# A change to a kernel

A Trainium2 kernel in raw Bass. Each change is traced through the code before it is run; then its result is given, and at the end why.

## The inputs

From the reference program:

~~~python
D_MODEL = 1024
BATCH = 1
SEQ = 2048
DEPTH = 1
DEC_BATCH = 8
DEC_SEQ = 4
PAST_LEN = 16384
PAGE_SIZE = 128
W_A = D_MODEL // 2
HGRN_EXPAND = 128
H_A = W_A // HGRN_EXPAND
DK = HGRN_EXPAND
DV = W_A // H_A
CHUNK = 32
W_B = D_MODEL // 2
POOL_WINDOWS = (2, 4, 8, 16)
N_POOL_GROUPS = len(POOL_WINDOWS)
G_B = W_B // N_POOL_GROUPS
POOL_BUF = max(POOL_WINDOWS) - 1
D_IN = 4 * W_A + 2 * W_B + 2 * D_MODEL
EPS = 1e-6
kernel_name = 'hgrn2_pool_gated_hybrid_step'
_drawn_inputs = setup_inputs
def setup_inputs(seed: int = 0) -> dict:
    key = jax.random.key(seed)
    ks = jax.random.split(key, 14)
    nrm = lambda k, s: jax.random.normal(k, s, jnp.float32)
    return {
        'x_prompt': nrm(ks[0], (BATCH, SEQ, D_MODEL)),
        'x_sample': nrm(ks[1], (DEC_BATCH, DEC_SEQ, D_MODEL)),
        'state_hgrn': 0.5 * nrm(ks[2], (DEPTH, DEC_BATCH, H_A, DK, DV)),
        'state_pool': nrm(ks[3], (DEPTH, DEC_BATCH, POOL_BUF, W_B)),
        'norm_g': 1.0 + 0.02 * nrm(ks[4], (DEPTH, D_MODEL)),
        'w_in': nrm(ks[5], (DEPTH, D_MODEL, D_IN)) * D_MODEL ** -0.5,
        'lb_logits': 0.1 * nrm(ks[6], (DEPTH + 1, W_A)),
        'hgrn_norm_g': 1.0 + 0.02 * nrm(ks[7], (DEPTH, DV)),
        'w_proj_a': nrm(ks[8], (DEPTH, W_A, D_MODEL)) * W_A ** -0.5,
        'w_pool': nrm(ks[9], (DEPTH, N_POOL_GROUPS, G_B, G_B)) * G_B ** -0.5,
        'pool_scale': 1.0 + 0.1 * nrm(ks[10], (DEPTH, W_B)),
        'w_proj_b': nrm(ks[11], (DEPTH, W_B, D_MODEL)) * W_B ** -0.5,
        'w_out': nrm(ks[12], (DEPTH, D_MODEL, D_MODEL)) * D_MODEL ** -0.5,
        'final_norm_g': 1.0 + 0.02 * nrm(ks[13], (D_MODEL,)),
    }
def setup_inputs(seed=0):
    import zlib
    import numpy as np
    out = dict(_drawn_inputs(seed))
    spreads = {}
    factors = {}
    for name, (base, spread) in spreads.items():
        noise = np.random.default_rng([zlib.crc32(name.encode()), seed]).standard_normal(out[name].shape)
        drawn = base * np.exp(spread * noise) if base else spread * noise
        out[name] = __import__('jax').numpy.asarray(drawn.astype(out[name].dtype))
    for name, factor in factors.items():
        out[name] = (out[name] * factor).astype(out[name].dtype)
    return out
~~~

## The kernel

This version passes the check below. Parts that the changes do not touch are left out, as marked.

~~~python
from contextlib import ExitStack
import numpy as np
import concourse.bass as bass
from concourse import mybir
F32 = mybir.dt.float32
F32R = mybir.dt.float32r
U32 = mybir.dt.uint32
ALU = mybir.AluOpType
ACT = mybir.ActivationFunctionType
P = 128
D = 1024
KD = D // P
SEQ = 2048
NB, NT = 8, 4
SAMPLE = NB * NT
T = 416
TILES = (SEQ + SAMPLE) // T
H = 4
G = 4
CHUNK = 32
NC = T // CHUNK
PT = T - SAMPLE
BUF = 15
WINDOWS = (2, 4, 8, 16)
EPS = 1e-6
QSCALE = float(P) ** -0.5
RAW = 2
RING = 4
AHEAD = RING - 1
UNITS = [(kind, h) for h in range(H) for kind in "fqig"]
UNITS += [(kind, g) for g in range(G) for kind in "ub"]
UNITS += [("ma", 0), ("mb", 0)]
for _j in range(1, KD):
    UNITS += [("ma", _j), ("mb", _j), ("y", _j - 1)]
UNITS += [("y", KD - 1)]
UNITS += [("out", _j) for _j in range(KD)]
NU = len(UNITS)
SLOT = {u: s for s, u in enumerate(UNITS)}
ACCS = []
for _kind, _i in UNITS:
    ACCS += [("ya", _i), ("yb", _i)] if _kind == "y" else [(_kind, _i)]
NA = len(ACCS)
ACC = {a: n for n, a in enumerate(ACCS)}
NZ = 4
LAST_ACC = [ACC[("yb", i)] if kind == "y" else ACC[(kind, i)] for kind, i in UNITS]
MIX_SLOT = {22: 0, 23: 1, 25: 2, 26: 3}
XSQ_SLOT = {28 + 2 * k: k for k in range(KD)}
XNORM = 46
H_SLOT = {47 + k: k for k in range(KD)}
B4_USES, B5_USES = [], []
for _s in range(NU):
    for _h in range(H):
        if _s == 4 * _h + 12:
            B4_USES.append(("ssq", _h))
        if _s == 4 * _h + 6:
            B4_USES.append(("tk", _h))
            B5_USES.append(("tv", _h))
        if _s == 4 * _h + 7:
            B4_USES.append(("scores", _h))
        if _s == 4 * _h + 9:
            B5_USES.append(("o", _h))
    if _s == XNORM:
        B4_USES.append(("xssq", 0))
B5_USES.append(("yssq", 0))
C_NG, C_GN, C_PS, C_FG, C_LB = 0, 8, 9, 13, 21
C_N = 29
Y_ORDER = [k for _, k in sorted([(4 * h + 13, h) for h in range(H)]
                                + [(s + 0.5, 4 + g) for s, g in MIX_SLOT.items()])]
MASKS = 21
ZEROED = 6
LB_STEPS = 8
RC_FIRST = G + 1
def step_kernel(nc, xT, w_all, consts, w_pool, s_in, buf_in, yT, sp_out, pp_out, ss_out, ps_out):
    with ExitStack() as ctx:
        start = (int(nc.sbuf_base) + 63) // 64 * 64
        top = [start]
        def put(name, shape, dt=F32, at=None, parts=P):
            size = 4 * int(np.prod(shape))
            if at is None:
                at = top[0]
                top[0] += (size + 31) // 32 * 32
            return nc.alloc_sbuf_tensor_at(name, [parts, *shape], dt, offset=at)
        def region(size):
            at = top[0]
            top[0] += (size + 31) // 32 * 32
            return at
        B = 4 * T
        wraw = [put(f"wraw{i}", [D]) for i in range(RAW)]
        whi = [put(f"whi{i}", [D], F32R) for i in range(RING)]
        wlo = [put(f"wlo{i}", [D], F32R) for i in range(RING)]
        hhi = [put(f"hhi{k}", [T], F32R) for k in range(KD)]
        hlo = [put(f"hlo{k}", [T], F32R) for k in range(KD)]
        yhi = [put(f"yhi{k}", [T], F32R) for k in range(KD)]
        ylo = [put(f"ylo{k}", [T], F32R) for k in range(KD)]
        r1 = region(16 * B)
        mhi = [put(f"mhi{k}", [T], F32R, r1 + k * B) for k in range(KD)]
        mlo = [put(f"mlo{k}", [T], F32R, r1 + (KD + k) * B) for k in range(KD)]
        r2 = region(KD * B)
        xin = put("xin", [KD, T], F32, r2)
        own = region(2 * B)
        hg = [r1 + i * B for i in range(16)] + [r2 + i * B for i in range(8)] + [own, own + B]
        names = ["b", "d", "dl", "e1", "e2", "e4", "e30", "e31", "q20", "q21", "ga0", "ga1", "ga2", "os",
                 "osq", "rst", "og0", "og1", "sf0", "sf1", "qf0", "qf1", "kin0", "kin1", "vt", "logf"]
        buf = {n: put("h_" + n, [T], F32, at) for n, at in zip(names, hg)}
        sf = [buf["sf0"], buf["sf1"]]
        qf = [buf["qf0"], buf["qf1"]]
        kin = [buf["kin0"], buf["kin1"]]
        ga = [buf["ga0"], buf["ga1"], buf["ga2"]]
        e3 = [buf["e30"], buf["e31"]]
        q2 = [buf["q20"], buf["q21"]]
        og = [buf["og0"], buf["og1"]]
        vt, logf, bc, dd, dl = buf["vt"], buf["logf"], buf["b"], buf["d"], buf["dl"]
        e1, e2, e4 = buf["e1"], buf["e2"], buf["e4"]
        o_sb, osq, rst = buf["os"], buf["osq"], buf["rst"]
        r3 = region(10 * B + 128)
        gA = [put(f"gA{i}", [T], F32, r3 + a * B) for i, a in enumerate((0, 2, 4))]
        gB = [put(f"gB{i}", [T], F32, r3 + a * B) for i, a in enumerate((1, 3, 5))]
        mA = [put(f"mA{i}", [T], F32, r3 + (6 + i) * B) for i in range(2)]
        mB = [put(f"mB{i}", [T], F32, r3 + (8 + i) * B) for i in range(2)]
        s_all = put("s_all", [NC, P], F32, r3)
        bg_own = region(B)
        bg = [put("bg0", [T], F32, bg_own), put("bg1", [T], F32, r3 + 4 * B), put("bg2", [T], F32, r3 + 5 * B)]
        pa = put("pa", [BUF + T], F32, r3 + 6 * B)
        pb = put("pb", [BUF + T], F32, r3 + 6 * B + 1728)
        pooled = [put(f"pooled{i}", [T], F32, r3 + 6 * B + 3456 + i * B) for i in range(2)]
        h32 = [put(f"h32_{i}", [T], F32, r3 + (4 + i) * B) for i in range(2)]
# ... lines 127 to 143 left out
        EXT = BUF + T
# ... lines 145 to 163 left out
        Z = [ctx.enter_context(nc.psum_tensor(f"Z{i}", [P, 512], F32)) for i in range(NZ)]
        B4, B5, B6, B7 = [ctx.enter_context(nc.psum_tensor(f"B{i}", [P, 512], F32)) for i in range(4, 8)]
        def sem(name):
            return ctx.enter_context(nc.semaphore(name))
# ... lines 168 to 174 left out
        whi_made, sq_made, sg_made, sb_made = sem("whi_made"), sem("sq_made"), sem("sg_made"), sem("sb_made")
        logf_made, exp_made, osq_made, rst_made = sem("logf_made"), sem("exp_made"), sem("osq_made"), sem("rst_made")
        xsq_made, xrs_made, hhi_made = sem("xsq_made"), sem("xrs_made"), sem("hhi_made")
        yhi_made, mhi_made, ysq_made, yrs_made = sem("yhi_made"), sem("mhi_made"), sem("ysq_made"), sem("yrs_made")
        yln_made, lbe_made = sem("yln_made"), sem("lbe_made")
        wlo_made, kin_made, b_made, d_made = sem("wlo_made"), sem("kin_made"), sem("b_made"), sem("d_made")
        q_made, s_made, s0_copied, og_made = sem("q_made"), sem("s_made"), sem("s0_copied"), sem("og_made")
        t1_made, ylo_made, rc_used, pooled_made = sem("t1_made"), sem("ylo_made"), sem("rc_used"), sem("pooled_made")
        hist_kept, ybm_made, mul_made, mlo_made = sem("hist_kept"), sem("ybm_made"), sem("mul_made"), sem("mlo_made")
        h32_made, hlo_made, y_made, vms_made = sem("h32_made"), sem("hlo_made"), sem("y_made"), sem("vms_made")
# ... lines 185 to 188 left out
        z_read = [sem(f"z_read{i}") for i in range(NZ)]
        b4_read, b5_read = sem("b4_read"), sem("b5_read")
        def nth(t, per, i):
            return t * per + (i + 1)
        def acc_ready(t, kind, i):
            return nth(t, NA, ACC[(kind, i)])
        def z_bank(kind, i):
            return Z[ACC[(kind, i)] % NZ]
        def z_sem(kind, i):
            return z_read[ACC[(kind, i)] % NZ]
        def z_done(t, kind, i):
            return nth(t, NA // NZ, ACC[(kind, i)] // NZ)
        def b4_done(t, use, h):
            return nth(t, len(B4_USES), B4_USES.index((use, h))) + 1
        def b5_done(t, use, h):
            return nth(t, len(B5_USES), B5_USES.index((use, h)))
        def landed(t, n):
            return 16 * (t * (NU // RAW) + n // RAW + 1)
        def s_value(t, last, h, i):
            per = 20 if last else NC
            return t * (H * NC) + h * per + i + 1
        def win_value(t, last, g, level, sample=False):
            before = sum(range(1, g + 1)) * (2 if last else 1)
            return t * 10 + before + (2 * level + sample if last else level) + 1
        def pooled_value(t, last, g):
            return t * G + g + 1
        block = ctx.enter_context(nc.Block())
        @block.sync
        def _(sp):
# ... lines 218 to 223 left out
            def tile(t, last):
                for s in range(NU):
                    if s == 3 and last:
                        sp.wait_ge(y_stored, 16 * (TILES - 1))
                        for h in range(2):
                            sp.dma_start(s0[h][:], s_in[h]).then_inc(s0_landed[h], 16)
                    n = s + RAW
                    if n < NU or not last:
                        sp.wait_ge(wlo_made, nth(t, NU, s))
                        sp.dma_start(wraw[n % RAW][:], w_all[n % NU]).then_inc(w_landed[n % RAW], 16)
                    if s == 29 and not last:
                        sp.wait_ge(ylo_made, nth(t, 8, 7))
                        sp.dma_start(xin[:], xT[t + 1]).then_inc(xin_landed, 16)
                    if last and s in (13, 17, 21, 25):
                        h = (s - 13) // 4
                        sp.wait_ge(s_made, s_value(t, last, h, 19))
# ... lines 240 to 262 left out
        def _(pe):
            def three(out, parts, k_rhs, first, final):
                (wh, wl), (xh, xl) = parts, k_rhs
                pe.matmul(out, wh, xh, start=first, stop=False)
                pe.matmul(out, wh, xl, start=False, stop=False)
                return pe.matmul(out, wl, xh, start=False, stop=final)
            def xnorm_sum(value):
                pe.wait_ge(xacc_made, value * (KD - 1))
                pe.matmul(B4[:, 0:T], ones[:], xacc[:], start=True, stop=True).then_inc(xssq_done, 1)
            def small(t, last, s):
                for h in range(H):
# ... lines 274 to 278 left out
                    if s == base + 6:
                        pe.wait_ge(z_sem("i", h), z_done(t, "i", h))
                        pe.wait_ge(b5_read, b5_done(t, "tv", h) - 1)
                        transposes(B5, vt, tv_done)
                        pe.wait_ge(k_made, nth(t, 2 * H, 2 * h + 1))
# ... lines 284 to 319 left out
                if s in MIX_SLOT:
# ... lines 321 to 326 left out
                    pe.matmul((B6, B7)[g % 2][:, 0:T], wpl[:, g, :], pooled[g % 2][:], start=True,
                              stop=True).then_inc(mix_done, 1)
                if s == XNORM and not last:
                    pe.wait_ge(b4_read, b4_done(t, "xssq", 0) - 1)
                    xnorm_sum(t + 2)
            def transposes(bank, src, done):
                for g in range(3):
                    pe.transpose(bank[:, g * P:(g + 1) * P], src[:, g * P:(g + 1) * P], ident[:])
                pe.transpose(bank[0:SAMPLE, 3 * P:4 * P], src[:, PT:T], ident[:]).then_inc(done, 1)
            def group(g, bank):
                pe.matmul(bank[:], ktm[:, g, :], vbd[:, g], start=True, stop=True).then_inc(p_done, 1)
            def outputs(t, last, h):
                pe.wait_ge(b4_read, b4_done(t, "scores", h))
                pe.wait_ge(b5_read, b5_done(t, "o", h) - 1)
                for g in range(3):
                    c = slice(g * P, (g + 1) * P)
# ... lines 343 to 358 left out
                                       start=False, stop=(b == NB - 1), skip_group_check=True)
                mm.then_inc(o_done, 1)
            def product(t, s, acc, blocks):
                n = ACC[acc]
                pe.wait_ge(z_read[n % NZ], t * (NA // NZ) + n // NZ)
                out = Z[n % NZ][:, 0:T]
                for i, (k, hi, lo, ready, value) in enumerate(blocks):
                    if ready is not None:
                        pe.wait_ge(ready, value)
                    c = slice(k * P, (k + 1) * P)
                    mm = three(out, (whi[s % RING][:, c], wlo[s % RING][:, c]), (hi[:], lo[:]), i == 0,
                               i == len(blocks) - 1)
                mm.then_inc(acc_done, 1)
            def tile(t, last):
                for s, (kind, i) in enumerate(UNITS):
                    small(t, last, s)
                    pe.wait_ge(wlo_made, nth(t, NU, s))
                    if kind == "y":
                        def ready(k):
                            return (ylo_made, nth(t, 8, Y_ORDER.index(k))) if i == 0 else (None, None)
                        product(t, s, ("ya", i), [(k, yhi[k], ylo[k], *ready(k)) for k in range(4)])
                        product(t, s, ("yb", i), [(k, yhi[k], ylo[k], *ready(k)) for k in range(4, 8)])
                    elif kind == "out":
                        product(t, s, (kind, i), [
                            (k, mhi[k], mlo[k], *((mlo_made, nth(t, KD, k)) if i == 0 else (None, None)))
                            for k in range(KD)])
                    else:
                        product(t, s, (kind, i), [
                            (k, hhi[k], hlo[k], *((hlo_made, nth(t, KD, k)) if s == 0 else (None, None)))
                            for k in range(KD)])
                pe.wait_ge(yacc_made, nth(t, KD - 1, KD - 2))
                pe.wait_ge(b5_read, b5_done(t, "yssq", 0) - 1)
                pe.matmul(B5[:, 0:T], ones[:], yacc[:], start=True, stop=True).then_inc(yssq_done, 1)
            pe.wait_ge(masks, MASKS)
            pe.wait_ge(zeroed, ZEROED)
            pe.wait_ge(cst_landed, 32)
            xnorm_sum(1)
            tile(0, False)
            with pe.Fori(1, TILES - 1) as t:
                tile(t, False)
            tile(TILES - 1, True)
        @block.scalar
        def _(act):
            def split(t, s_or_n):
                n = s_or_n
                act.wait_ge(w_landed[n % RAW], landed(t, n))
                act.activation(whi[n % RING][:], wraw[n % RAW][:], ACT.Copy).then_inc(whi_made, 1)
            def x_square(value, k):
                if k == 0:
                    act.wait_ge(xin_landed, 16 * value)
                if k >= 3:
                    act.wait_ge(xacc_made, (value - 1) * (KD - 1) + k - 2)
                act.activation(xacc[:] if k == 0 else xsq[k % 2][:], xin[:, k, :],
                               ACT.Square).then_inc(xsq_made, 1)
            def x_norm(value):
                act.wait_ge(xssq_done, value)
                act.activation(xrs[:], B4[:, 0:T], ACT.Ln, bias=eps_t[:], scale=1.0 / D).then_inc(b4_read, 1)
            def x_norm_exp(value, b4_value):
                act.wait_ge(b4_read, b4_value)
                act.activation(xrs[:], xrs[:], ACT.Exp, scale=-0.5).then_inc(xrs_made, 1)
            def h_hi(value, k):
                act.wait_ge(h32_made, (value - 1) * KD + k + 1)
                act.activation(hhi[k][:], h32[k % 2][:], ACT.Copy).then_inc(hhi_made, 1)
            def sigmoid(t, kind, i, out, done):
                act.wait_ge(acc_done, acc_ready(t, kind, i))
                act.activation(out[:], z_bank(kind, i)[:, 0:T], ACT.Sigmoid).then_inc(done, 1)
            def decays(t, last, h):
                act.wait_ge(z_sem("f", h), z_done(t, "f", h))
                act.activation(logf[:], sf[h % 2][:], ACT.Ln, bias=lb0[:, h:h + 1],
                               scale=oml[:, h:h + 1]).then_inc(logf_made, 1)
                act.wait_ge(b_made, nth(t, H, h))
                act.activation(e3[h % 2][:], bc[:], ACT.Exp).then_inc(exp_made, 1)
                act.wait_ge(d_made, nth(t, 2 * H, 2 * h))
                act.activation(e1[:], dd[:], ACT.Exp).then_inc(exp_made, 1)
                act.activation(e2[:], dd[:], ACT.Exp, scale=-1.0).then_inc(exp_made, 1)
                act.wait_ge(d_made, nth(t, 2 * H, 2 * h + 1))
                act.activation(e4[:], dl[:], ACT.Exp).then_inc(exp_made, 1)
            def head_norm(t, h):
                act.wait_ge(ssq_done, nth(t, H, h))
                act.activation(rst[:], B4[:, 0:T], ACT.Ln, bias=eps_t[:], scale=1.0 / P).then_inc(b4_read, 1)
                act.wait_ge(b4_read, b4_done(t, "ssq", h))
                act.activation(rst[:], rst[:], ACT.Exp, scale=-0.5).then_inc(rst_made, 1)
            def tile(t, last):
                for s in range(NU):
                    if s + AHEAD < NU or not last:
                        act.wait_ge(acc_done, t * NA + (LAST_ACC[s - 1] + 1 if s else 0))
                        split(t, s + AHEAD)
                    for h in range(H):
                        if s == 4 * h + 1:
                            sigmoid(t, "f", h, sf[h % 2], z_sem("f", h))
                        if s == 4 * h + 2:
                            sigmoid(t, "q", h, qf[h % 2], sq_made)
                        if s == 4 * h + 3:
                            act.wait_ge(acc_done, acc_ready(t, "i", h))
                            act.activation(vt[:], z_bank("i", h)[:, 0:T], ACT.Copy).then_inc(z_sem("i", h), 1)
                        if s == 4 * h + 4:
                            sigmoid(t, "g", h, ga[h % 3], sg_made)
                            decays(t, last, h)
                        if s == 4 * h + 12:
                            head_norm(t, h)
                        if s == 4 * h + 6:
                            act.wait_ge(tv_done, nth(t, H, h))
                            act.activation(vtm[:, 0:3, :], B5[:, 0:3 * P].rearrange("p (g v) -> p g v", v=P), ACT.Copy)
                            act.activation(vtm[0:SAMPLE, 3, :], B5[0:SAMPLE, 3 * P:4 * P],
                                           ACT.Copy).then_inc(b5_read, 1)
                        if s == 4 * h + 9:
                            act.wait_ge(o_done, nth(t, H, h))
                            act.activation(osq[:], B5[:, 0:T], ACT.Square).then_inc(osq_made, 1)
                            act.activation(o_sb[:], B5[:, 0:T], ACT.Copy).then_inc(b5_read, 1)
                        if s == 4 * h + 13:
                            act.wait_ge(og_made, nth(t, H, h))
                            act.activation(yhi[h][:], og[h % 2][:], ACT.Copy).then_inc(yhi_made, 1)
                    for g in range(G):
                        if s == 17 + 2 * g:
                            act.wait_ge(acc_done, acc_ready(t, "u", g))
                            act.wait_ge(hist_kept, t * G)
                            z = z_bank("u", g)
                            if last:
                                act.activation(ext[:, g, BUF:BUF + PT], z[:, 0:PT], ACT.Copy)
                                act.activation(exts[:, g, :, BUF:BUF + NT],
                                               z[:, PT:T].rearrange("p (b n) -> p b n", n=NT),
                                               ACT.Copy).then_inc(z_sem("u", g), 1)
                            else:
                                act.activation(ext[:, g, BUF:EXT], z[:, 0:T], ACT.Copy).then_inc(z_sem("u", g), 1)
                        if s == 18 + 2 * g:
                            if g == 3:
                                act.wait_ge(ylo_made, nth(t, 8, Y_ORDER.index(4)))
                            sigmoid(t, "b", g, bg[g % 3], sb_made)
                    if s in MIX_SLOT:
                        g = MIX_SLOT[s]
                        act.wait_ge(ybm_made, nth(t, G, g))
                        act.activation(yhi[4 + g][:], bg[g % 3][:], ACT.Copy).then_inc(yhi_made, 1)
                    kind, j = UNITS[s - 1] if s else (None, 0)
                    if kind == "ma":
                        sigmoid(t, "ma", j, gA[j % 3], z_sem("ma", j))
                    if kind == "mb":
                        sigmoid(t, "mb", j, gB[j % 3], z_sem("mb", j))
                    if s in XSQ_SLOT and not last:
                        x_square(t + 2, XSQ_SLOT[s])
                    if s == XNORM and not last:
                        x_norm(t + 2)
                        x_norm_exp(t + 2, b4_done(t, "xssq", 0))
                    if kind == "y":
                        act.wait_ge(merged, nth(t, KD, j))
                        act.activation(mhi[j][:], mA[j % 2][:], ACT.Copy).then_inc(mhi_made, 1)
                    if s in H_SLOT and not last:
                        h_hi(t + 2, H_SLOT[s])
                    if kind == "out":
                        y_square(t, j)
                y_square(t, KD - 1)
                act.wait_ge(yssq_done, t + 1)
                act.activation(yrs[:], B5[:, 0:T], ACT.Ln, bias=eps_t[:], scale=1.0 / D).then_inc(b5_read, 1)
                act.wait_ge(b5_read, b5_done(t, "yssq", 0))
                act.activation(yrs[:], yrs[:], ACT.Exp, scale=-0.5).then_inc(yrs_made, 1)
            def y_square(t, j):
                act.wait_ge(z_sem("out", j), z_done(t, "out", j))
                if j >= 3:
                    act.wait_ge(yacc_made, nth(t, KD - 1, j - 3))
                act.activation(yacc[:] if j == 0 else ysq[j % 2][:], xres[:, j, :], ACT.Square).then_inc(ysq_made, 1)
            act.wait_ge(zeroed, ZEROED)
            for k in range(KD):
                x_square(1, k)
            for n in range(RAW):
                split(0, n)
            act.wait_ge(lb_made, 3)
            act.activation(lb[:, 3:5], lb[:, 3:5], ACT.Exp).then_inc(lbe_made, 1)
            x_norm(1)
            x_norm_exp(1, 1)
            for n in range(RAW, AHEAD):
                split(0, n)
            for k in range(KD):
                h_hi(1, k)
            act.wait_ge(lb_made, LB_STEPS)
            tile(0, False)
            with act.Fori(1, TILES - 1) as t:
                tile(t, False)
            tile(TILES - 1, True)
        @block.vector
        def _(dve):
            def split(t, n):
                dve.wait_ge(whi_made, nth(t, NU, n))
                dve.tensor_tensor(wlo[n % RING][:], wraw[n % RAW][:], whi[n % RING][:].bitcast(F32),
                                  ALU.subtract).then_inc(wlo_made, 1)
            def h_block(value, k):
                if k == 0:
                    dve.wait_ge(xrs_made, value)
                if k >= 2:
                    dve.wait_ge(hhi_made, (value - 1) * KD + k - 1)
                dve.scalar_tensor_tensor(out=h32[k % 2][:], in0=xin[:, k, :], scalar=cst[:, C_NG + k:C_NG + k + 1],
                                         in1=xrs[:], op0=ALU.mult, op1=ALU.mult).then_inc(h32_made, 1)
                dve.wait_ge(hhi_made, (value - 1) * KD + k + 1)
                dve.tensor_tensor(hlo[k][:], h32[k % 2][:], hhi[k][:].bitcast(F32), ALU.subtract).then_inc(hlo_made, 1)
            def gated(t, kind, i, out, made, scalar):
                dve.wait_ge(made, nth(t, 4, i))
                dve.scalar_tensor_tensor(out=out[:], in0=z_bank(kind, i)[:, 0:T], scalar=scalar, in1=out[:],
                                         op0=ALU.mult, op1=ALU.mult).then_inc(z_sem(kind, i), 1)
            def sums(t, last, h):
                dve.wait_ge(logf_made, nth(t, H, h))
                parts = [(0, PT, CHUNK, smask[:, 0:PT]), (PT, T, NT, smask_s[:])] if last else [(0, T, CHUNK, smask[:])]
                for lo, hi, n, mask in parts:
                    ins = dve.tensor_tensor_scan(bc[:, lo:hi], mask, logf[:, lo:hi], 0.0, ALU.mult, ALU.add)
                ins.then_inc(b_made, 1)
                dve.wait_ge(b_made, nth(t, H, h))
                for out, at, sign in ((dd, 0, 1), (dl, 1, -1)):
                    for lo, hi, n, _ in parts:
                        v = bc[:, lo:hi].rearrange("p (c n) -> p c n", n=n)
                        m = n // 2 if at == 0 else n - 1
                        r = v[:, :, m:m + 1].broadcast_to([P, (hi - lo) // n, n])
                        o = out[:, lo:hi].rearrange("p (c n) -> p c n", n=n)
                        a, b = (v, r) if sign == 1 else (r, v)
                        ins = dve.tensor_tensor(o, a, b, ALU.subtract)
                    ins.then_inc(d_made, 1)
                dve.wait_ge(z_sem("q", h), z_done(t, "q", h))
                dve.wait_ge(exp_made, nth(t, 4 * H, 4 * h))
                dve.tensor_tensor(q2[h % 2][:], qf[h % 2][:], e3[h % 2][:], ALU.mult).then_inc(q_made, 1)
                dve.wait_ge(exp_made, nth(t, 4 * H, 4 * h + 1))
                dve.tensor_tensor(e1[:], qf[h % 2][:], e1[:], ALU.mult).then_inc(q_made, 1)
            def update(t, last, h, c):
                g, j = c // 4, c % 4
                if j == 0:
                    dve.wait_ge(p_done, p_value(t, last, h, g))
                if c:
                    dve.wait_ge(s_made, s_value(t, last, h, c - 1))
                s_in = s_all[:, c, :] if c else carry[:, h, :]
                s_out = carry[:, h, :] if c == (11 if last else 12) else s_all[:, c + 1, :]
                e = c * CHUNK + CHUNK - 1
                dve.scalar_tensor_tensor(out=s_out, in0=s_in, scalar=e3[h % 2][:, e:e + 1],
                                         in1=(B6, B7)[g % 2][:, j * P:(j + 1) * P], op0=ALU.mult,
                                         op1=ALU.add).then_inc(s_made, 1)
            def p_value(t, last, h, g):
                return t * 4 * H + h * (5 if last else 4) + g + 1
            def sample_update(t, h, b):
                if b % 4 == 0:
                    dve.wait_ge(p_done, p_value(t, True, h, 3 + b // 4))
                if b == 0:
                    dve.wait_ge(s0_landed[h % 2], 16 * (h // 2 + 1))
                    if h:
                        dve.wait_ge(snew_stored, 16 * h)
                e = PT + b * NT + NT - 1
                dve.scalar_tensor_tensor(out=snew[:, b, :], in0=s0[h % 2][:, b, :], scalar=e3[h % 2][:, e:e + 1],
                                         in1=(B7, B6)[b // 4][:, (b % 4) * P:(b % 4 + 1) * P], op0=ALU.mult,
                                         op1=ALU.add).then_inc(s_made, 1)
            def means(t, last, g):
# ... lines 602 to 607 left out
                if g >= 2:
                    dve.wait_ge(mix_done, nth(t, G, g - 2))
                dve.tensor_tensor(ptmp[:], src[:, BUF:2 * BUF], rc[:, g, :], ALU.mult).then_inc(ptmp_made, 1)
                dve.scalar_tensor_tensor(out=pooled[g % 2][:, BUF:n], in0=src[:, 2 * BUF:BUF + n], scalar=1.0 / w,
                                         in1=ext[:, g, 2 * BUF:BUF + n], op0=ALU.mult, op1=ALU.subtract)
                if last:
                    dve.scalar_tensor_tensor(
                        out=pooled[g % 2][:, PT:T].rearrange("p (b n) -> p b n", n=NT), in0=srcs[:, :, BUF:BUF + NT],
                        scalar=1.0 / w, in1=exts[:, g, :, BUF:BUF + NT], op0=ALU.mult, op1=ALU.subtract)
                dve.wait_ge(ptmp_made, nth(t, G, g))
                dve.tensor_tensor(pooled[g % 2][:, 0:BUF], ptmp[:], ext[:, g, BUF:2 * BUF],
# ... lines 619 to 622 left out
            def merge(t, j):
                for acc, gate, out, n in (("ya", gA, mA, 0), ("yb", gB, mB, 1)):
                    dve.wait_ge(acc_done, acc_ready(t, acc, j))
                    dve.wait_ge(z_sem("m" + acc[1], j), z_done(t, "m" + acc[1], j))
                    dve.tensor_tensor(out[j % 2][:], z_bank(acc, j)[:, 0:T], gate[j % 3][:],
                                      ALU.mult).then_inc(z_sem(acc, j), 1)
                dve.wait_ge(mhi_made, nth(t, KD, j))
                dve.tensor_tensor(mlo[j][:], mA[j % 2][:], mhi[j][:].bitcast(F32), ALU.subtract).then_inc(mlo_made, 1)
            def residual(t, j):
                if j == 0:
                    dve.wait_ge(xres_landed, 16 * t + 16)
                dve.wait_ge(acc_done, acc_ready(t, "out", j))
                dve.tensor_tensor(xres[:, j, :], z_bank("out", j)[:, 0:T], xres[:, j, :],
                                  ALU.add).then_inc(z_sem("out", j), 1)
            def tile(t, last):
                for s in range(NU):
                    if s + AHEAD < NU or not last:
                        split(t, s + AHEAD)
                    for h in range(H):
                        if s == 4 * h + 1:
                            dve.wait_ge(z_sem("f", h), z_done(t, "f", h))
                            dve.tensor_scalar(kin[h % 2][:], sf[h % 2][:], noml[:, h:h + 1], oml[:, h:h + 1],
                                              ALU.mult, ALU.add).then_inc(kin_made, 1)
                        if s == 4 * h + 2:
                            gated(t, "q", h, qf[h % 2], sq_made, QSCALE)
                        if s == 4 * h + 4:
                            gated(t, "g", h, ga[h % 3], sg_made, cst[:, C_GN:C_GN + 1])
                            sums(t, last, h)
                        if s == 4 * h + 6:
                            dve.wait_ge(b5_read, b5_done(t, "tv", h))
                            for j in range(4):
                                ng = 4 if j == 0 and not last else 3
                                r = slice(CHUNK * j, CHUNK * (j + 1))
                                dve.tensor_copy(vbd[r, 0:ng, j, :], vtm[r, 0:ng, :]).then_inc(vbd_made, 1)
                            dve.wait_ge(tk_done, nth(t, H, h))
                            dve.tensor_copy(ktm[:, 0:3, :], B4[:, 0:3 * P].rearrange("p (g v) -> p g v", v=P))
                            dve.tensor_copy(ktm[0:SAMPLE, 3, :], B4[0:SAMPLE, 3 * P:4 * P]).then_inc(b4_read, 1)
                            if last:
                                for half, out in enumerate((vbd[0:SAMPLE, 3], vms[0:SAMPLE])):
                                    dve.tensor_tensor(
                                        out, vtm[0:SAMPLE, 3:4, :].broadcast_to([SAMPLE, 4, P]),
                                        bmask[0:SAMPLE, 4 * half:4 * half + 4].unsqueeze(2).broadcast_to([SAMPLE, 4, P]),
                                        ALU.mult).then_inc(vms_made, 1)
                        if s == 4 * h + 7:
                            dve.wait_ge(sc_done, nth(t, H, h))
                            dve.wait_ge(o_done, t * H + h)
                            if h == 0:
                                dve.wait_ge(s_made, t * H * NC)
                            dve.tensor_copy(s_all[:, 0, :], carry[:, h, :]).then_inc(s0_copied, 1)
                            dve.copy_predicated(at_sb[:, 0:PT], cmask[:].bitcast(U32).rearrange("p a b c -> p (a b c)"),
                                                B4[:, 0:PT])
                            out3, mask3 = (ats[0:SAMPLE, :], cmask_s[0:SAMPLE]) if last else (
                                at_sb[0:SAMPLE, PT:T], cmask[0:SAMPLE, 0, 0:1, :])
                            dve.copy_predicated(out3, mask3.bitcast(U32).rearrange("p a b -> p (a b)"),
                                                B4[0:SAMPLE, PT:T]).then_inc(b4_read, 1)
                            for c in range(8):
                                update(t, last, h, c)
                        if s == 4 * h + 8:
                            for c in range(8, 12 if last else NC):
                                update(t, last, h, c)
                            if last:
                                for b in range(4):
                                    sample_update(t, h, b)
                        if s == 4 * h + 9 and last:
                            for b in range(4, NB):
                                sample_update(t, h, b)
                        if s == 4 * h + 12:
                            dve.wait_ge(b5_read, b5_done(t, "o", h))
                            dve.wait_ge(rst_made, nth(t, H, h))
                            dve.tensor_tensor(og[h % 2][:], o_sb[:], rst[:], ALU.mult).then_inc(t1_made, 1)
                            dve.wait_ge(t1_made, nth(t, H, h))
                            dve.tensor_tensor(og[h % 2][:], og[h % 2][:], ga[h % 3][:], ALU.mult).then_inc(og_made, 1)
                        if s == 4 * h + 13:
                            dve.wait_ge(yhi_made, nth(t, 8, Y_ORDER.index(h)))
                            dve.tensor_tensor(ylo[h][:], og[h % 2][:], yhi[h][:].bitcast(F32),
                                              ALU.subtract).then_inc(ylo_made, 1)
                    for g in range(G):
                        if s == 18 + 2 * g:
                            gated(t, "b", g, bg[g % 3], sb_made, cst[:, C_PS + g:C_PS + g + 1])
                        if s == 18 + 2 * g:
                            means(t, last, g)
                    if s in MIX_SLOT:
                        g = MIX_SLOT[s]
                        dve.wait_ge(mix_done, nth(t, G, g))
                        dve.wait_ge(z_sem("b", g), z_done(t, "b", g))
                        dve.tensor_tensor(bg[g % 3][:], (B6, B7)[g % 2][:, 0:T], bg[g % 3][:],
                                          ALU.mult).then_inc(ybm_made, 1)
                        dve.wait_ge(yhi_made, nth(t, 8, Y_ORDER.index(4 + g)))
                        dve.tensor_tensor(ylo[4 + g][:], bg[g % 3][:], yhi[4 + g][:].bitcast(F32),
                                          ALU.subtract).then_inc(ylo_made, 1)
                    kind, j = UNITS[s - 1] if s else (None, 0)
                    if kind == "y":
                        merge(t, j)
                    if kind == "out":
                        residual(t, j)
                    if s in H_SLOT and not last:
                        h_block(t + 2, H_SLOT[s])
                    if s == 27 and not last:
                        for g in range(G):
                            ins = dve.memset(rc[:, g, :], 1.0 / WINDOWS[g])
                        ins.then_inc(rc_used, 1)
                residual(t, KD - 1)
                dve.wait_ge(yrs_made, t + 1)
                for j in range(KD):
                    dve.scalar_tensor_tensor(out=xres[:, j, :], in0=xres[:, j, :],
                                             scalar=cst[:, C_FG + j:C_FG + j + 1], in1=yrs[:], op0=ALU.mult,
                                             op1=ALU.mult).then_inc(y_made, 1)
            zero = [ext[:, :, 0:BUF], carry[:], vbd[:], at_sb[:], ats[:]]
            for z in zero:
                dve.memset(z, 0.0).then_inc(zeroed, 1)
            dve.memset(eps_t[:], EPS).then_inc(zeroed, 1)
            for n in range(RAW):
                split(0, n)
            dve.wait_ge(cst_landed, 32)
            l0, l1 = cst[:, C_LB:C_LB + H], cst[:, C_LB + H:C_LB + 2 * H]
            dve.tensor_tensor(lb[:, 5], l0, l1, ALU.max).then_inc(lb_made, 1)
            dve.wait_ge(lb_made, 1)
            dve.tensor_tensor(lb[:, 3], l0, lb[:, 5], ALU.subtract).then_inc(lb_made, 1)
            dve.tensor_tensor(lb[:, 4], l1, lb[:, 5], ALU.subtract).then_inc(lb_made, 1)
            dve.wait_ge(lbe_made, 1)
            dve.tensor_tensor(lb[:, 6], lb[:, 3], lb[:, 4], ALU.add).then_inc(lb_made, 1)
            dve.wait_ge(lb_made, 4)
            dve.reciprocal(lb[:, 7], lb[:, 6]).then_inc(lb_made, 1)
            dve.wait_ge(lb_made, 5)
            dve.tensor_tensor(lb[:, 0], lb[:, 3], lb[:, 7], ALU.mult).then_inc(lb_made, 1)
            dve.wait_ge(lb_made, 6)
            dve.tensor_scalar(lb[:, 1], lb[:, 0], -1.0, 1.0, ALU.mult, ALU.add).then_inc(lb_made, 1)
            dve.wait_ge(lb_made, 7)
            dve.tensor_scalar(lb[:, 2], lb[:, 1], -1.0, None, ALU.mult).then_inc(lb_made, 1)
            dve.wait_ge(masks, MASKS)
            for g in range(G):
                dve.tensor_scalar(rc[:, g, :], rc[:, g, :], float(WINDOWS[g]), None, ALU.min).then_inc(rc_used, 1)
# ... lines 755 to 766 left out
        def _(pool):
            count = [0]
            def step(ins):
                ins.then_inc(masks, 1)
                count[0] += 1
                pool.wait_ge(masks, count[0])
            def x_sum(value, k):
                pool.wait_ge(xsq_made, (value - 1) * KD + k + 1)
                if k > 1:
                    pool.wait_ge(xacc_made, (value - 1) * (KD - 1) + k - 1)
                pool.tensor_tensor(xacc[:], xacc[:], xsq[k % 2][:], ALU.add).then_inc(xacc_made, 1)
            def y_sum(t, j):
                pool.wait_ge(ysq_made, nth(t, KD, j))
                if j > 1:
                    pool.wait_ge(yacc_made, nth(t, KD - 1, j - 2))
                pool.tensor_tensor(yacc[:], yacc[:], ysq[j % 2][:], ALU.add).then_inc(yacc_made, 1)
            def wins(level):
                return lambda lo, hi: (pa, pb)[level % 2][:, lo:hi]
            def windows(t, last, g):
                pool.wait_ge(z_sem("u", g), z_done(t, "u", g))
                if g == 0 and last:
                    pool.wait_ge(buf_landed, 16)
                if g >= 1:
# ... lines 790 to 811 left out
            def tile(t, last):
                for s in range(NU):
                    for h in range(H):
                        if s == 4 * h + 4:
                            pool.wait_ge(kin_made, nth(t, H, h))
                            pool.wait_ge(exp_made, nth(t, 4 * H, 4 * h + 2))
                            pool.tensor_tensor(e2[:], kin[h % 2][:], e2[:], ALU.mult).then_inc(k_made, 1)
                            pool.wait_ge(exp_made, nth(t, 4 * H, 4 * h + 3))
                            pool.tensor_tensor(e4[:], kin[h % 2][:], e4[:], ALU.mult).then_inc(k_made, 1)
                    for g in range(G):
                        if s == 17 + 2 * g:
                            windows(t, last, g)
                    kind, j = UNITS[s - 1] if s else (None, 0)
                    if kind == "y":
                        pool.wait_ge(z_sem("yb", j), z_done(t, "yb", j))
                        pool.wait_ge(z_sem("ya", j), z_done(t, "ya", j))
                        pool.tensor_tensor(mA[j % 2][:], mA[j % 2][:], mB[j % 2][:], ALU.add).then_inc(merged, 1)
                    if s in XSQ_SLOT and not last and XSQ_SLOT[s]:
                        x_sum(t + 2, XSQ_SLOT[s])
                    if kind == "out" and j:
                        y_sum(t, j)
                y_sum(t, KD - 1)
# ... lines 834 to 866 left out
def column_block(w, c):
    k = w.shape[0] // P
    return w[:, c:c + P].reshape(k, P, P).transpose(1, 0, 2).reshape(P, k * P)
def kernel(x_prompt, x_sample, state_hgrn, state_pool, norm_g, w_in, lb_logits, hgrn_norm_g, w_proj_a, w_pool,
# ... lines 871 to 899 left out
    args = [nc.dram_tensor(n, v.shape, mybir.dt.from_np(v.dtype), kind="ExternalInput").ap()
            for n, v in arrays.items()]
    args += [nc.dram_tensor(n, v, F32, kind="ExternalOutput").ap() for n, v in outs.items()]
# ... lines 903 to 914 left out
~~~

## The check

Each version is built for the chip and then run in the instruction-level simulator with its race detector on. The run must end, and the outputs must be finite and agree with the reference within bounds. A version can fail by a data race, a semaphore race, a deadlock, NaN or inf, wrong values, a read of memory that it has not written, or a refusal by the build. The simulator fills memory that was never written with NaN and refuses most reads of bytes that still belong to an earlier tile.

## Change 1, to the kernel above

~~~diff
--- before.py
+++ after.py
@@ -68,6 +68,7 @@
                                 + [(s + 0.5, 4 + g) for s, g in MIX_SLOT.items()])]
 MASKS = 21
 ZEROED = 6
+LN_EXP = "natural_log_exp_and_others"
 LB_STEPS = 8
 RC_FIRST = G + 1
 def step_kernel(nc, xT, w_all, consts, w_pool, s_in, buf_in, yT, sp_out, pp_out, ss_out, ps_out):
@@ -411,6 +412,7 @@
                 act.activation(xacc[:] if k == 0 else xsq[k % 2][:], xin[:, k, :],
                                ACT.Square).then_inc(xsq_made, 1)
             def x_norm(value):
+                act.preload_act_table_set(LN_EXP)
                 act.wait_ge(xssq_done, value)
                 act.activation(xrs[:], B4[:, 0:T], ACT.Ln, bias=eps_t[:], scale=1.0 / D).then_inc(b4_read, 1)
             def x_norm_exp(value, b4_value):
@@ -453,9 +455,6 @@
                             act.activation(vt[:], z_bank("i", h)[:, 0:T], ACT.Copy).then_inc(z_sem("i", h), 1)
                         if s == 4 * h + 4:
                             sigmoid(t, "g", h, ga[h % 3], sg_made)
-                            decays(t, last, h)
-                        if s == 4 * h + 12:
-                            head_norm(t, h)
                         if s == 4 * h + 6:
                             act.wait_ge(tv_done, nth(t, H, h))
                             act.activation(vtm[:, 0:3, :], B5[:, 0:3 * P].rearrange("p (g v) -> p g v", v=P), ACT.Copy)
@@ -468,6 +467,12 @@
                         if s == 4 * h + 13:
                             act.wait_ge(og_made, nth(t, H, h))
                             act.activation(yhi[h][:], og[h % 2][:], ACT.Copy).then_inc(yhi_made, 1)
+                    if s % 4 == 0 and 4 <= s <= 24:
+                        act.preload_act_table_set(LN_EXP)
+                        if s <= 16:
+                            decays(t, last, s // 4 - 1)
+                        if s >= 12:
+                            head_norm(t, s // 4 - 3)
                     for g in range(G):
                         if s == 17 + 2 * g:
                             act.wait_ge(acc_done, acc_ready(t, "u", g))
@@ -506,6 +511,7 @@
                     if kind == "out":
                         y_square(t, j)
                 y_square(t, KD - 1)
+                act.preload_act_table_set(LN_EXP)
                 act.wait_ge(yssq_done, t + 1)
                 act.activation(yrs[:], B5[:, 0:T], ACT.Ln, bias=eps_t[:], scale=1.0 / D).then_inc(b5_read, 1)
                 act.wait_ge(b5_read, b5_done(t, "yssq", 0))
@@ -515,6 +521,7 @@
                 if j >= 3:
                     act.wait_ge(yacc_made, nth(t, KD - 1, j - 3))
                 act.activation(yacc[:] if j == 0 else ysq[j % 2][:], xres[:, j, :], ACT.Square).then_inc(ysq_made, 1)
+            act.preload_act_table_set(LN_EXP)
             act.wait_ge(zeroed, ZEROED)
             for k in range(KD):
                 x_square(1, k)
@@ -686,16 +693,17 @@
                         if s == 4 * h + 9 and last:
                             for b in range(4, NB):
                                 sample_update(t, h, b)
-                        if s == 4 * h + 12:
-                            dve.wait_ge(b5_read, b5_done(t, "o", h))
-                            dve.wait_ge(rst_made, nth(t, H, h))
-                            dve.tensor_tensor(og[h % 2][:], o_sb[:], rst[:], ALU.mult).then_inc(t1_made, 1)
-                            dve.wait_ge(t1_made, nth(t, H, h))
-                            dve.tensor_tensor(og[h % 2][:], og[h % 2][:], ga[h % 3][:], ALU.mult).then_inc(og_made, 1)
                         if s == 4 * h + 13:
                             dve.wait_ge(yhi_made, nth(t, 8, Y_ORDER.index(h)))
                             dve.tensor_tensor(ylo[h][:], og[h % 2][:], yhi[h][:].bitcast(F32),
                                               ALU.subtract).then_inc(ylo_made, 1)
+                    if s % 4 == 0 and 12 <= s <= 24:
+                        h = s // 4 - 3
+                        dve.wait_ge(b5_read, b5_done(t, "o", h))
+                        dve.wait_ge(rst_made, nth(t, H, h))
+                        dve.tensor_tensor(og[h % 2][:], o_sb[:], rst[:], ALU.mult).then_inc(t1_made, 1)
+                        dve.wait_ge(t1_made, nth(t, H, h))
+                        dve.tensor_tensor(og[h % 2][:], og[h % 2][:], ga[h % 3][:], ALU.mult).then_inc(og_made, 1)
                     for g in range(G):
                         if s == 18 + 2 * g:
                             gated(t, "b", g, bg[g % 3], sb_made, cst[:, C_PS + g:C_PS + g + 1])
~~~

### Trace

1. Hunks in diff order.
 - The constant `LN_EXP` is added.
 - `x_norm` gains a table preload before its `xssq_done` wait.
 - In the ACT tile, `decays` and `head_norm` leave the `h` loop. They run after it at `s` = 4, 8, ..., 24, behind a preload. They write logf, e1, e2, e3, e4 and rst, read B4 among others, and increment logf_made, exp_made, b4_read, rst_made.
 - A preload precedes the final `yssq_done` wait, and another opens the ACT stream.
 - In the DVE tile, the og block (waits on b5_read, rst_made and t1_made; touches o_sb, rst, ga, og; increments t1_made and og_made) leaves the `h` loop and runs after it at `s` = 12, 16, 20, 24.

2. Index coverage. `decays` formerly ran at 4h+4 = 4, 8, 12, 16; the new `s // 4 - 1` gives heads 0, 1, 2, 3 there. `head_norm` ran at 4h+12 = 12, 16, 20, 24; `s // 4 - 3` gives 0, 1, 2, 3. The DVE block has the same slots and heads. Increments per tile stay at 4 logf_made, 16 exp_made, 4 rst_made, 4 t1_made and 4 og_made, so every `nth` value still matches. The local `h` in DVE is not used later in the slot, because the following code iterates `g`.

3. Order at s=12. ACT formerly ran head_norm(0), sigmoid g2, decays(2). It now runs sigmoid g2, decays(2), head_norm(0). DVE formerly ran og(0), updates of head 1, gated g2, sums(2). It now runs updates(1), gated g2, sums(2), og(0). At s=16 the heads are one higher. At s=20, DVE runs updates(3) and then og(2), while ACT has only head_norm(2). At s=4 and s=8 only decays runs, in its old place.

4. Is there a cycle between ACT and DVE at s=12? decays(2) issues Ln, then waits `b_made` 3 (tile 0). DVE sums(2) waits logf_made 3, which that Ln gives, then makes b_made 3 and d_made 5 and 6. It then waits exp_made 9 and 10, which ACT gives after b_made 3 and d_made 5. The last ACT wait, d_made 6, is already issued by DVE before its exp waits. Next, head_norm(0) waits ssq_done from PE, and DVE og(0) waits rst_made 1. Both streams moved the same way. Had only one moved, DVE would wait rst_made while ACT waited b_made.

5. Can PE hold this up? Its s=12 `small` lines are partly left out. ssq(0) needs osq_made from ACT s=9. In `B4_USES` the order is tk0, scores0, tk1, scores1, ssq0, tk2, so the next B4 use after ssq0 is at s=14. outputs(1) at s=13 waits only for the scores(1) read. Updates of head 1 now run without waiting for rst_made, so DVE reaches them sooner. Product g3 (ACC 15, Z3) needs g2 read, done by `gated` in s=12 ahead of any rst wait. The printed lines show no PE wait that needs head_norm(0) before decays(2).

6. The moved DVE waits formerly stood before sums(2). Was `b5_read` o(0) guarding `q2[0]`, which sums(2) overwrites while PE outputs(0) may read it? At s=11 DVE does `dve.wait_ge(o_done, t * H + h)` with h=1, so outputs(0) has finished. Also, ACT waited o_done(0) at s=9 before giving logf_made(2). For sums(3) at s=16, s=15 waits o_done for head 1. Both q2 halves are covered.

7. s_all writes by updates(1) from c=8 on at s=12: their last PE readers are outputs(0), covered by the same wait at s=11. For updates(3) at s=20, the s=19 wait covers outputs(2). B6 and B7 reads remain behind p_done. In the last tile, sample_update(head 1) keeps its own `snew_stored` and s0_landed waits, and the SP store at s=13 needs only head 0's s_made and wlo_made values reached earlier.

8. e3: decays(2) writes e3[0], whose last readers are updates(0) at s=7..9. The e3 exponential waits b_made(2), which DVE issues after them. decays(3) writes e3[1], read by updates(1) at s=12, now and before ahead of sums(3). Could e1, e2 or e4 still be in use? ACT's `sigmoid(t, "g", h, ...)` waits for the accumulator of slot 4h+3, and PE ran scores(h-1) in `small` of that slot first. The PSUM page of the Trainium skill says matmuls complete in program order.

9. bc, dd, dl and logf: sums(2) overwrites bc, dd and dl after logf_made(2), and ACT finished reading them in decays(1), earlier in its FIFO. The logf rewrite follows b_made(1), waited in decays(1). head_norm touches none of them.

10. og(0) is later on DVE, so its inputs live longer. ga[0] is rewritten by sigmoid g3 at s=16, but ACT waits og_made(0) at s=13. For o_sb, at s=13 the h=0 branch waits og_made(0) before the h=1 branch writes osq and o_sb. rst is rewritten by head_norm(1) at s=16, again after that wait. og[0] is rewritten at s=20 by og(2), after the DVE ylo(0) read at s=13 and past the ACT yhi(0) copy whose yhi_made DVE waited for. head_norm's second step still waits its own b4_read, as the same-engine hazard on rst needs; og's second step keeps its t1_made wait.

11. B4: DVE's next access is tk2 at s=14, after PE has waited for earlier reads. Could another b4_read increment satisfy head_norm's wait for ssq0? DVE can increment only after tk_done(2), and the printed XNORM code shows PE's pattern of waiting `done - 1` first; the head lines are left out and unchanged. Z waits of decays(3) at s=16 still precede ACT's u0 read at s=17.

12. Slot s=24: head_norm(3) and og(3) still precede the `g` loop, whose g=3 branch waits ylo_made value 4 in tile 0, made by DVE at s=22. The xin reload waits all eight ylo_made. No alias in r1 or r2 is reached earlier.

13. Preloads. The Trainium skill (ScalarE: Activation LUTs) names `natural_log_exp_and_others` as holding exp and ln, with cheap functions in every set. Sigmoid is not stated to be in it; by that page the back end places a load before activations that need one. The preload has no tensor operand. Whether the builder accepts this method and string is not shown; the name matches the documented set exactly.

14. Weighing. The riskiest new access is sums(2) writing `q2[0]` before the moved b5_read wait, closed by `dve.wait_ge(o_done, t * H + h)` at s=11. The deadlock risk closes because both engines swapped alike. What remains is the unseen preload interface and the hidden PE lines. The forecast is a pass.

Verdict before the run: it passes the check (chance of passing: 88 in 100).

### Result

The version passed the check.

## Why change 1 passed

A near version deadlocked:

~~~text
DeadlockException: Deadlock detected!
simulate(): machine quiescent with 15 timeline(s) still parked — deadlock:
  Core 0: DVE waits for ACT, ACT waits for DVE.
  The program has branches, so an instruction said to be still to come may never run.
  Core 0: DVE is stuck at I-7990 (TensorTensor, kernel.py:699): rst_made (Sem128) is 0 and must be >= 1. ACT I-6303 (Activation, kernel.
~~~

From that version to this one:

~~~diff
--- before.py
+++ after.py
@@ -694,14 +694,15 @@
                             for b in range(4, NB):
                                 sample_update(t, h, b)
-                        if s == 4 * h + 12:
-                            dve.wait_ge(b5_read, b5_done(t, "o", h))
-                            dve.wait_ge(rst_made, nth(t, H, h))
-                            dve.tensor_tensor(og[h % 2][:], o_sb[:], rst[:], ALU.mult).then_inc(t1_made, 1)
-                            dve.wait_ge(t1_made, nth(t, H, h))
-                            dve.tensor_tensor(og[h % 2][:], og[h % 2][:], ga[h % 3][:], ALU.mult).then_inc(og_made, 1)
                         if s == 4 * h + 13:
                             dve.wait_ge(yhi_made, nth(t, 8, Y_ORDER.index(h)))
                             dve.tensor_tensor(ylo[h][:], og[h % 2][:], yhi[h][:].bitcast(F32),
                                               ALU.subtract).then_inc(ylo_made, 1)
+                    if s % 4 == 0 and 12 <= s <= 24:
+                        h = s // 4 - 3
+                        dve.wait_ge(b5_read, b5_done(t, "o", h))
+                        dve.wait_ge(rst_made, nth(t, H, h))
+                        dve.tensor_tensor(og[h % 2][:], o_sb[:], rst[:], ALU.mult).then_inc(t1_made, 1)
+                        dve.wait_ge(t1_made, nth(t, H, h))
+                        dve.tensor_tensor(og[h % 2][:], og[h % 2][:], ga[h % 3][:], ALU.mult).then_inc(og_made, 1)
                     for g in range(G):
                         if s == 18 + 2 * g:
~~~

The risky place is slot 12. ACT now runs `decays(t, last, s // 4 - 1)` for head 2 before `head_norm(t, s // 4 - 3)` for head 0. `decays` issues Ln, then waits `b_made` 3, which only DVE's `sums` for head 2 gives.

In the near version DVE still had the og block under `if s == 4 * h + 12` inside the head loop. There head 0 comes before head 2, so DVE stopped at `dve.wait_ge(rst_made, nth(t, H, h))`. The message agrees: `rst_made` is 0 and must be >= 1, at a TensorTensor, with DVE and ACT waiting on each other. ACT's stuck Activation is likely the `e3` Exp behind `b_made`; the printed message stops before naming it.

Here `if s % 4 == 0 and 12 <= s <= 24:` stands after the head loop. `sums` for head 2 therefore runs first, ACT finishes `decays` and reaches `head_norm`, and `rst_made` becomes 1. In the kernel before the change, both engines handled head 0's norm before head 2's decays.

Running `sums` earlier is safe for `q2[0]`, because `dve.wait_ge(o_done, t * H + h)` at slot 11, with h = 1, already shows head 0's outputs done. The deciding rule comes from the code: an in-order stream must issue the increment its partner is waiting for before it waits on an increment that the partner gives only later.

On a chip. No chip run of this version is shown, and a pass in the simulator leaves that open.

The trace in hindsight. The forecast was right. Step 4 decided it: it ran slot 12 with real values and stated "Had only one moved, DVE would wait rst_made while ACT waited b_made", which is the near version's failure, where only ACT moved. As a general claim that sentence is too broad: had only DVE moved, ACT would still run `head_norm` for head 0 before `decays` for head 2, and neither engine's printed waits would close that cycle. Step 5 is also false where it says that outputs(1) "waits only for the scores(1) read": the printed `outputs` also waits `b5_read`, for the reads of B5 before it, which ACT gives in slots 6 to 10, so the forecast is not hurt. The conclusions of the other steps hold against the printed lines. Steps 6 to 11 close buffers whose order or lifetime changed. Steps 5 and 11 rested partly on left-out PE head lines. Step 13 left open whether the builder takes `preload_act_table_set` with that name; the pass settles that for the build and the simulator. The pass also shows that the hidden PE lines cause no deadlock with the new order.

To carry over. When a block is moved past another on one in-order engine and the two engines exchange semaphores in both blocks, walk one slot where both blocks run, on both streams, and check that the partner's blocks have the same order.
